# A change to a kernel

A Trainium2 kernel in raw Bass. Each change is traced through the code before it is run; then its result is given, and at the end why.

## The inputs

From the reference program:

~~~python
D_MODEL = 1024
BATCH = 1
SEQ = 256
DEPTH = 2
A_HEADS = 4
A_HEAD_DIM = 128
D_A = A_HEADS * A_HEAD_DIM
CHUNK = 128
B_GROUPS = 4
D_B = D_MODEL - D_A
B_CONV = 3
D_IN_AB = 2 * D_A + 3 * D_B
D_RNN = D_MODEL
LRU_HEADS = 8
LRU_HEAD_DIM = D_RNN // LRU_HEADS
C_CONV = 4
LRU_C = 8.0
N_GROUPS = 4
EXPERTS_PER_GROUP = 8
N_EXPERTS = N_GROUPS * EXPERTS_PER_GROUP
TOP_K = 2
D_EXPERT = 512
MOE_BLOCK = 128
N_EVEN = (DEPTH + 1) // 2
N_ODD = DEPTH // 2
EPS = 1e-6
POOL_WINDOWS = (2, 4, 8, 16)
POOL_GROUPS = len(POOL_WINDOWS)
POOL_GROUP_DIM = D_MODEL // 8
POOL_DIM = POOL_GROUPS * POOL_GROUP_DIM
POOL_WMAX = max(POOL_WINDOWS)
HEAD_DIM = 64
N_Q_HEADS = D_MODEL // 128
N_KV_HEADS = 2
GQA_GROUP = N_Q_HEADS // N_KV_HEADS
ATTN_DIM = N_Q_HEADS * HEAD_DIM
KV_DIM = N_KV_HEADS * HEAD_DIM
WINDOW = 128
BLOCK = 128
ROPE_THETA = 500000.0
ROT_DIM = HEAD_DIM // 4
N_BRANCHES = 2
IN_DIM = POOL_DIM + ATTN_DIM + 2 * KV_DIM + N_BRANCHES * D_MODEL
D_FF = 2816
def setup_inputs(seed=0):
    out = dict(first_inputs(seed))
    for name, value in second_inputs(seed + 1).items():
        if name != "x":
            out[name + "_2"] = value
    return out
def setup_inputs(seed=0):
    import zlib
    import numpy as np
    out = dict(_drawn_inputs(seed))
    spreads = {}
    factors = {'c_b_a': 8.0,
     'c_b_x': 5.849,
     'moe_b_rg': 4.089,
     'q_norm_2': 8.0,
     'k_norm_2': 8.0,
     'sinks_2': 46.118}
    for name, (base, spread) in spreads.items():
        noise = np.random.default_rng([zlib.crc32(name.encode()), seed]).standard_normal(out[name].shape)
        drawn = base * np.exp(spread * noise) if base else spread * noise
        out[name] = __import__('jax').numpy.asarray(drawn.astype(out[name].dtype))
    for name, factor in factors.items():
        out[name] = (out[name] * factor).astype(out[name].dtype)
    return out
~~~

## The kernel

This version passes the check below. Parts that the changes do not touch are left out, as marked.

~~~python
import numpy as np
import concourse.bass as bass
from concourse import mybir
from concourse.alu_op_type import AluOpType as ALU
F32 = mybir.dt.float32
I32 = mybir.dt.int32
BF16 = mybir.dt.bfloat16
F32R = mybir.dt.float32r
ACTF = mybir.ActivationFunctionType
X = mybir.AxisListType.X
P = 128
D = 1024
KD = D // P
T = 256
# ... lines 15 to 18 left out
N_GROUPS, PER_GROUP = 4, 8
N_EXP = N_GROUPS * PER_GROUP
D_EXP = 512
FE = D_EXP // P
CAP = 32
QUAD = P // CAP
QUADS = N_EXP // QUAD
D_FF = 2816
GF = 2
N_GRP = D_FF // P // GF
# ... lines 29 to 37 left out
CHUNK = 256
RING_F = KD * CHUNK
EXP_F = KD * D_EXP
WORK_F = 8912
SCRATCH_F = 10080
def constant_table():
    i = np.arange(P)
    parts = [("ident", np.eye(P)), ("ones", np.ones((P, P))), ("mean", np.full((P, P), 1.0 / D))]
# ... lines 46 to 48 left out
    parts.append(("iota", np.tile(np.arange(CAP, dtype=np.float64), (P, 1))))
    parts.append(("rank", np.tile(PER_GROUP - np.arange(PER_GROUP), (P, 1))))
# ... lines 51 to 56 left out
    parts.append(("rcount", np.tile(cnt.reshape(1, -1), (P, 1))))
# ... lines 58 to 60 left out
    where, at = {}, 0
    for name, v in parts:
        where[name] = (at, v.shape[1])
        at += v.shape[1]
    return where, np.concatenate([v for _, v in parts], axis=1).astype(np.float32)
def small_layout():
    cols = [("norm_mix_g", 2 * KD), ("norm_ffn_g", 2 * KD), ("norm_final_g", KD),
# ... lines 68 to 72 left out
    where, at = {}, 0
    for name, n in cols:
        where[name] = (at, n)
        at += n
    return where, at
def dense_chunks():
    def cols(n, l, c0, w=CHUNK):
# ... lines 80 to 119 left out
    def up(self, *event):
        self.n += self.step
        self.at[event] = self.n
        return self.sem
# ... lines 124 to 128 left out
    def wait_ge(self, signal, *event):
        value = signal.value(event)
        if self.seen.get(signal.name, 0) < value:
            self.seen[signal.name] = value
            self.e.wait_ge(signal.sem, value)
def build(nc, a, out, known):
    G, V, S, TE = nc.gpsimd, nc.vector, nc.scalar, nc.tensor
    PE, ACT, DVE, POOL, SP = (Waiting(e) for e in (nc.tensor, nc.scalar, nc.vector, nc.gpsimd, nc.sync))
    mm = nc.tensor.matmul
# ... lines 138 to 142 left out
    products = signal("products")
    rounded = signal("rounded")
    acted = signal("acted")
    remainder = signal("remainder")
    vec = signal("vec")
# ... lines 148 to 154 left out
    tail_loaded = [[signal(f"tail{x}{f}_loaded", 16) for f in range(4)] for x in range(2)]
# ... lines 156 to 158 left out
    cw, _ = constant_table()
# ... lines 160 to 168 left out
    def k_view(ap, n):
        return ap.rearrange("p (k n) -> p k n", n=n)
    consts, _ = place("consts", n_const)
    small, _ = place("small", n_small)
    xflat, _ = place("xT", KD * T)
# ... lines 174 to 176 left out
    rinv, _ = place("rinv", T + 8)
    root_inverse, rinv, of_token = rinv, rinv[:, 0:T], rinv[:, T:T + TT]
    both = [place(n, KD)[0] for n in ("gain_both", "gain_squared")]
    most_tokens, _ = place("most_tokens", 2, I32)
    zeros, _ = place("zeros", 256, F32)
    zeros = nc.alloc_sbuf_tensor_at("zeros16", [P, 512], BF16, offset=_)[:, :]
    probe, _ = place("probe", 1)
    n_route = KD * (N_GROUPS + N_EXP)
    routers, _ = place("routers", 2 * n_route)
# ... lines 186 to 197 left out
    h_both, _ = place("h_both", 2 * KD * T, F32R, lent_at + 16 * RING_F)
# ... lines 199 to 202 left out
    scratch, _ = place("scratch", SCRATCH_F, F32, ring3_at + 16 * GF * T)
    ps = nc.alloc_psum_tensor("ps", [P, 8, 512], F32)
    bank = [ps[:, b, :] for b in range(8)]
    again_done = {(l, tag): (nc.alloc_semaphore(f"pe_{tag}{l}"), nc.alloc_semaphore(f"act_{tag}{l}"),
                             nc.alloc_semaphore(f"dve_{tag}{l}"),
                             [nc.alloc_semaphore(f"matrix{s}_{tag}{l}") for s in range(RING)],
# ... lines 209 to 234 left out
    y_slots = wk(D)
    silu_g, hid, hidT = ([wk(2 * P) for _ in range(2)] for _ in range(3))
    pick, pick_g, spread = wk(TT * P), wk(TT * P), wk(T)
# ... lines 238 to 297 left out
    for key in halved:
# ... lines 299 to 301 left out
    FIRST = {"ab": ("ab", 0), "lru": ("lru", 0), "f10": ("f10", "g", 0)}
    AS_LOADED = [key for key, _, split in chunks
                 if key in [*FIRST.values()] + [("lru", 8 + c) for c in range(4)] and not split]
# ... lines 305 to 307 left out
        return key[1] in ("d", "wp", "wa") or key[0] in AS_COLUMNS and key[1] in (0, 1)
    def tile_of(ap, key, f):
        if by_rows(key):
            return ap[:, f * D:(f + 1) * D]
        return k_view(ap, CHUNK)[:, :, f * P:(f + 1) * P]
    def half_of(key, f, j):
        ap = w_halves[halves_of[key]][j][:, f * D:(f + 1) * D]
        return ap if by_rows(key) else k_view(ap, P)
# ... lines 316 to 321 left out
    before = dict(zip(STAGES, ["in"] + STAGES))
# ... lines 323 to 335 left out
    hT_free = {"lru": (products, "gather", 0, QUADS - 1, 1),
               "f10": (products, "gather", 1, QUADS - 1, 1)}
    def x_event(s, q):
# ... lines 339 to 341 left out
        return (vec, "mx", int(p[3]), QUADS - 1, q) if p.startswith("moe") else (vec, "x", p, q)
# ... lines 343 to 347 left out
        DVE.seen[vec.name] = vec.n
# ... lines 349 to 353 left out
    whole_h = view(work, 0, KD)
# ... lines 355 to 357 left out
    N_MATRIX = 2 * QUADS * RING
    LAST_PAIR = 2 * QUADS - 1
    def places(l):
# ... lines 361 to 371 left out
        last, after = {}, []
        for n, where in enumerate(taken):
            after.append(last.get(where))
            last[where] = n
        return taken, after, last
    PLACES = [places(l) for l in range(2)]
    def matrix_event(l, pr, s):
        ring, i = PLACES[l][0][pr * RING + s]
        at = {"a": 0, "b": 3, "x": 6, "w": 9}[ring] + i
        return (expert_ring + extra + further_places)[at], (matrix_loaded + extra_loaded + further_loaded)[at]
    FURTHER = [expert_ring[0:3] + expert_ring[4:6] + [extra[EXTRA[l][1][0] // 2]] for l in range(2)]
    def read_by(l, n):
        pr, s = divmod(n, RING)
        return ("gu", l, pr, s // 2) if s < 4 else ("down", l, pr)
    def last_of(l, *where):
        return read_by(l, PLACES[l][2][where])
    PT_BANK = (0, 1, 4, 5, 6, 7)
    BRANCH_BANK = ((2, 3, 0, 1), (4, 5, 6, 7))
    GATE_BANK = ((1, 3), (2, 0))
    def pe_program(_):
        emptied = [()] * 8
        def claim(b, *by):
            if emptied[b]:
                PE.wait_ge(*emptied[b])
            emptied[b] = by
        def keep_awake(n, b):
            if emptied[b]:
                PE.wait_ge(*emptied[b])
            for _ in range(n):
                mm(bank[b], zeros[:, 0:P], zeros[:, :], start=True, stop=True)
        def triple(o, w, x, start, stop, **kw):
            mm(o, w[0], x[0], start=start, stop=False, **kw)
            mm(o, w[0], x[1], start=False, stop=False, **kw)
            return mm(o, w[1], x[0], start=False, stop=stop, **kw)
        def square_mean(s, b):
            claim(b, acted, "rms", s)
            PE.wait_ge(vec, "ss", s)
            mm(bank[b][:, 0:T], C("mean"), square_sum[:, 0:T], start=True, stop=False)
            ins = mm(bank[b][:, 0:T], C("mean"), square_sum[:, T:2 * T], start=False, stop=True)
            if s in AS_COLUMNS:
                for tt in range(TT):
                    for j in range(2):
                        ins = mm(bank[b][:, T + tt:T + tt + 1], square_sum[:, j * T + tt * P:j * T + (tt + 1) * P],
                                 C("mean")[:, 0:1], start=j == 0, stop=j == 1)
            if s == "f10":
                PE.wait_ge(vec, "final_sum")
                ins = mm(bank[b][:, T:2 * T], C("mean"), final_sum, start=True, stop=True)
            ins.then_inc(products.up("ms", s), 1)
        def tile_products(key, b, ready, x=h_halves, ks=range(KD), between=None):
            w = weights(key)
            for f in range(2):
# ... lines 423 to 425 left out
                for n, k in enumerate(ks):
                    PE.wait_ge(*ready(k))
# ... lines 428 to 430 left out
        def rows_in_steps(key, b, ready, steps, x=h_halves, said=None):
            w = weights(key)
            PE.wait_ge(remainder, key, 1)
            for ks in steps:
                for f in range(2):
                    for k in ks:
                        PE.wait_ge(*ready(k))
                        ins = triple(bank[b][:, f * T:(f + 1) * T], [v[:, f, k, :] for v in w], [v[:, k, :] for v in x],
                                     f == k == 0, False, skip_group_check=True)
# ... lines 440 to 443 left out
        def split_products(key, b, s, between=None):
            w = weights(key)
            for f in range(2):
# ... lines 447 to 449 left out
                for k in range(KD):
                    PE.wait_ge(remainder, "h", s, k)
                    mm(bank[b + f], w[0][:, f, k, :], h_pairs[:, k, :], start=k == 0, stop=False)
                PE.wait_ge(remainder, key, f)
                for k in range(KD):
                    ins = mm(bank[b + f][:, 0:T], w[1][:, f, k, :], h_halves[0][:, k, :], start=False, stop=k == KD - 1)
                ins.then_inc(products.up(key, f), 1)
        def split_by_rows(key, b, s):
            w = weights(key)
            for ks in (range(6), range(6, KD)):
                for f in range(2):
                    PE.wait_ge(rounded, key, f)
                    for k in ks:
                        PE.wait_ge(remainder, "h", s, k)
                        mm(bank[b + f], w[0][:, f, k, :], h_pairs[:, k, :], start=k == 0, stop=False, skip_group_check=True)
            for f in range(2):
                PE.wait_ge(remainder, key, f)
                for k in range(KD):
                    ins = mm(bank[b + f][:, 0:T], w[1][:, f, k, :], h_halves[0][:, k, :], start=False, stop=k == KD - 1,
                             skip_group_check=True)
# ... lines 470 to 492 left out
        def project(s, first, ready, ks=range(KD), x=h_halves, steps=((0, 1, 2, 3, 4, 5), (6, 7))):
# ... lines 494 to 529 left out
        def sums_of_tokens(s, q):
            if q == 2:
                for tt in range(TT):
                    claim(5 * tt, acted, "rms", s, tt)
# ... lines 534 to 536 left out
            x = k_view(square_sum, T) if q == 2 else pair(squares_of_moe, 3)
            for tt in range(TT):
                for j in range(2):
                    ins = mm(bank[5 * tt][:, 0:1], x[:, j, tt * P:(tt + 1) * P], C("mean")[:, 0:1],
# ... lines 541 to 543 left out
        def ab():
            PE.wait_ge(vec, "zeros")
            keep_awake(16, 7)
            claim(1, acted, "v", 0)
            claim(2, acted, "v", 1)
# ... lines 549 to 553 left out
            for j, b in enumerate((3, 4, 5, 6, 7, 1, 3, 4)):
                claim(b, vec, *out_of[j])
# ... lines 556 to 559 left out
                if j == 1:
                    PE.wait_ge(vec, "ws", NA - 1)
                    claim(2, acted, "wsT")
# ... lines 563 to 565 left out
                if j == 6:
                    PE.wait_ge(vec, "ln", 1)
                    claim(0, vec, "ya", 1)
                    claim(2, vec, "ya", 3)
                    for h in range(NA):
                        for c in range(TT):
                            ins = mm(bank[h // 2 * 2][:, (h % 2) * T + c * P:(h % 2) * T + (c + 1) * P],
# ... lines 573 to 575 left out
        def lru():
            wa, wx = (k_view(slot(("lru", n))[:, 0:KD * P], P) for n in ("c_w_a", "c_w_x"))
            def gates(g):
                for m in range(2):
                    b = GATE_BANK[g % 2][m]
                    claim(b, acted, "tanh", g, m)
                    for f in range(2):
                        h = 2 * g + f
                        PE.wait_ge(vec, "xr", h)
                        ins = mm(bank[b][:, f * T:(f + 1) * T], (wa, wx)[m][:, h, :], lru_xr[:, h, :], start=True, stop=True)
                    ins.then_inc(products.up("gate", g, m), 1)
            for j, b in enumerate((0, 1, 2, 0)):
                claim(b, vec, "xr_in", j)
                if j:
                    tile_products(("lru", j), b, h_of("lru"))
                else:
                    first_products("lru", b)
# ... lines 593 to 596 left out
            for j in range(4):
# ... lines 598 to 601 left out
                claim(4 + j, vec, "scaled_gate", j)
                tile_products(("lru", 4 + j), 4 + j, h_of("lru"), between=(lambda: gates(2)) if j == 1 else None)
            project("lru", 8, lambda k: (remainder, "gy", k // 2))
        def whole_by_rows(s, first, ready, x):
            for q in range(3):
                for j in range(2):
                    key = (s, first + j)
                    w = k_view(slot(key), CHUNK)
                    PE.wait_ge(dense_loaded[place_of[key]], *key)
                    for k in ((0, 1, 2, 3), (4, 5), (6, 7))[q]:
                        PE.wait_ge(*ready(k))
                        for f in range(2):
                            ins = mm(bank[1 + j][:, f * T:(f + 1) * T], w[:, k, f * P:(f + 1) * P], x[:, k, :],
# ... lines 615 to 630 stand in the diff
                PE.wait_ge(acted, "whole", "ab", k)
                if k < 2:
                    PE.wait_ge(first_loaded)
                else:
                    PE.wait_ge(dense_loaded[place_of[key]], *key)
                for tt in range(TT):
                    ins = mm(bank[b + tt], whole_h[:, k, tt * P:(tt + 1) * P], w[:, k, :], start=k == 0, stop=False)
            ins.then_inc(products.up(key, 1), 1)
        def moe(l):
            s = f"moe{l}"
            for b in range(4):
                claim(1 + b, acted, "h_tok", l, b)
# ... lines 643 to 649 left out
            claim(7, vec, "ranked", l)
            b7 = bank[7]
            mm(b7[:, 0:N_EXP], C("before"), chosen[:, 0, :], start=True, stop=True)
            mm(b7[:, N_EXP:2 * N_EXP], C("ones"), chosen[:, 0, :], start=True, stop=False)
            mm(b7[:, N_EXP:2 * N_EXP], C("before"), chosen[:, 1, :], start=False, stop=True)
            mm(b7[:, 2 * N_EXP:3 * N_EXP], C("ones"), chosen[:, 0, :], start=True, stop=False)
            mm(b7[:, 2 * N_EXP:3 * N_EXP], C("ones"), chosen[:, 1, :], start=False, stop=True).then_inc(
                products.up("ranked", l), 1)
            PE.wait_ge(acted, "h_tok", l, 3)
            for qd in range(QUADS):
                if qd == QUADS - 1:
# ... lines 661 to 665 left out
        def gather(b):
            for k in range(4 * b, 4 * b + 4):
                for tt in range(TT):
                    ins = mm(bank[b][:, (k % 4) * P:(k % 4 + 1) * P], h_tok[:, tt * D + k * P:tt * D + (k + 1) * P],
                             pick[:, tt * P:(tt + 1) * P], start=tt == 0, stop=tt == TT - 1)
            return ins
        def gate_up(pr, m, matrix, ks=range(KD)):
            half = D_EXP // 2
            for k in ks:
                for x in range(2):
                    w = k_view(matrix[x], D_EXP)
                    for hf in range(2):
                        c = (2 * x + hf) * CAP
                        ins = mm(bank[2 + pr][c:c + CAP, m * half:(m + 1) * half],
# ... lines 680 to 694 stand in the diff
                ins = TE.transpose(bank[b][:, q * P:(q + 1) * P], src[:, q * P:(q + 1) * P], C("ident"))
            return ins
        def combine(b, q):
            for j in range(2):
                ins = mm(bank[b][:, j * T:(j + 1) * T], y_slots[:, (2 * q + j) * P:(2 * q + j + 1) * P], spread,
                         start=True, stop=True)
            return ins
        def quad(l, qd):
            PE.wait_ge(vec, "pick", l, qd)
            claim(0, acted, "xs", l, qd)
            gather(0).then_inc(products.up("gather", l, qd, 0), 1)
            claim(1, vec, "xs", l, qd)
            gather(1).then_inc(products.up("gather", l, qd, 1), 1)
            claim(5, acted, "spread", l, qd)
# ... lines 709 to 712 left out
            for pr in range(2):
                claim(2 + pr, vec, "hid", l, qd, pr)
                for m in range(2):
                    if 2 * qd + pr == LAST_PAIR and m == 1:
                        last_up(l, pr)
                        continue
                    matrix = []
                    for x in range(2):
                        where, event = matrix_event(l, 2 * qd + pr, 2 * m + x)
                        PE.wait_ge(event, l, 2 * qd + pr, 2 * m + x)
                        matrix.append(where)
                    if 2 * qd + pr + m == 0:
                        gate_up(pr, m, matrix, range(KD // 2)).then_inc(products.up("gu", l, 0, 0, "half"), 1)
                        gate_up(pr, m, matrix, range(KD // 2, KD)).then_inc(products.up("gu", l, 0, 0), 1)
                        continue
                    gate_up(pr, m, matrix).then_inc(products.up("gu", l, 2 * qd + pr, m), 1)
                PE.wait_ge(vec, "hid", l, qd, pr)
                claim(4, vec, "hidT", l, qd, pr)
# ... lines 731 to 741 stand in the diff
                    PE.wait_ge(event, l, 2 * qd + pr, 4 + x)
                    matrix.append(where)
                down_pair(pr, matrix).then_inc(products.up("down", l, 2 * qd + pr), 1)
            PE.wait_ge(acted, "y", l, qd)
            PE.wait_ge(acted, "spread", l, qd)
            for q, b in enumerate((5, 0, 1, 4)):
                if q == 2:
                    PE.wait_ge(vec, "y", l, qd)
                claim(b, vec, "mx", l, qd, q)
                combine(b, q).then_inc(products.up("comb", l, qd, q), 1)
        def last_up(l, pr):
            matrix = [matrix_event(l, LAST_PAIR, 2 + x) for x in range(2)]
            for i in range(2):
                for x in range(2):
                    PE.wait_ge(up_loaded[x][i], l)
# ... lines 757 to 771 stand in the diff
                further(l, "more", 1)
                with TE.If(most > 2 * CAP):
                    further(l, "rest", T // CAP - 2)
        def further(l, tag, passes):
            fp, fa, fv, fm, _ = again_done[l, tag]
            with TE.Fori(0, passes) as p:
                with TE.Fori(0, QUADS) as g:
                    it = p * QUADS + g
                    TE.wait_ge(fv, it * 14 + 4)
                    gather(0).then_inc(fp, 1)
# ... lines 782 to 785 left out
                    for pr in range(2):
# ... lines 787 to 793 left out
                        down_pair(pr, FURTHER[l][4:6]).then_inc(fp, 1)
                    TE.wait_ge(fa, it * 5 + 5)
                    TE.wait_ge(fv, it * 14 + 10)
                    for q, b in enumerate((5, 0, 1, 4)):
                        ins = combine(b, q)
                    ins.then_inc(fp, 1)
                    TE.wait_ge(fv, it * 14 + 14)
        def ffn(s):
            def gate_up_of(g):
                mean_in = ("g", 1) if s == "f10" else None
                for kind, b in GLU_BANK.items():
                    key = (s, kind[0], g)
                    for f in range(2):
                        claim(b + f, *((acted, "part") if key in AS_LOADED else (vec, "joined")), s, kind, g)
                    if key in AS_LOADED:
                        first_products(s, b)
                    else:
                        if (kind, g) == ("gate", 0):
                            split_by_rows(key, b, s)
                            continue
# ... lines 814 to 816 left out
            def down(g):
# ... lines 818 to 820 left out
                last = g == N_GRP - 1
                steps = [(f, k) for f in range(GF) for k in range(KD)]
                if last:
                    steps = [(f, k) for q in range(4) for f in range(GF) for k in (2 * q, 2 * q + 1)]
                    PE.wait_ge(remainder, key, 1)
                for n, (f, k) in enumerate(steps):
                    PE.wait_ge(remainder, key, f)
                    ins = triple(bank[4 + k // 2][:, (k % 2) * T:(k % 2 + 1) * T], [v[:, f, k, :] for v in w],
                                 [h[:, f * T:(f + 1) * T] for h in x], g == f == k % 2 == 0, False, skip_group_check=True)
                    if last and n % 4 == 3:
                        ins.then_inc(products.up(key, "q", n // 4), 1)
                    elif not last and k == KD - 1:
                        ins.then_inc(products.up(key, f), 1)
            gate_up_of(0)
            for g in range(1, N_GRP):
                gate_up_of(g)
                if g == 1:
                    for q in range(4):
                        claim(4 + q, vec, "x", s, q)
                down(g - 1)
            down(N_GRP - 1)
        def mix(l):
            s = f"m{l}"
            for j in range(13):
                b = 1 + j if j < 3 else 6 + j % 2
                if j < 2:
                    if j == 0:
                        claim(1, acted, "qkv", s, 0)
                        claim(2, acted, "qkv", s, 1)
# ... lines 850 to 852 left out
                elif j == 2:
                    claim(b, acted, "qkv", s, j)
# ... lines 855 to 946 left out
        if by_rows(key) and key[1] in (0, 1) or key[0][0] == "m" and key[1] == 2:
# ... lines 948 to 950 left out
        if key[1] in ("wp", "wa"):
            return "branch", key[0], int(key[1] == "wa"), 2 * key[2] + 1
        return key, f
    def act_program(_):
# ... lines 955 to 960 left out
        def hi(key, halves=(0, 1)):
            ACT.wait_ge(dense_loaded[place_of[key]], *key)
            for f in halves:
                if held_before[key]:
                    ACT.wait_ge(products, *used(held_before[key], f))
                if key[0] in ("lru", "f10"):
                    where = ("b", halves_of[key]) if halves_of[key] < 2 else ("w", 1)
                    ACT.wait_ge(products, *last_of(0 if key[0] == "lru" else 1, *where))
                S.copy(half_of(key, f, 0), tile_of(slot(key), key, f)).then_inc(rounded.up(key, f), 1)
# ... lines 970 to 986 left out
        def whole(s, ks=range(KD)):
            for k in ks:
# ... lines 989 to 991 left out
                S.activation(whole_h[:, k, :], xT[:, k, :], ACTF.Copy, scale=GAIN[s][:, k:k + 1]).then_inc(
# ... lines 993 to 1004 left out
        def ab():
# ... lines 1006 to 1026 left out
            S.copy(wsT.rearrange("p h t -> p (h t)"), bank[2]).then_inc(acted.up("wsT"), 1)
# ... lines 1028 to 1038 left out
            for q in (0, 2, 1, 3):
                ACT.wait_ge(products, ("ab", 9), *(("rows", q) if q < 3 else (1,)))
                ACT.wait_ge(vec, *(("yb", q - 2) if q > 1 else ("ya", 2 * q + 1)))
                S.copy(pair(h_halves[0], q), pair(ab_y, q)).then_inc(rounded.up("y", q), 1)
# ... lines 1043 to 1054 left out
        def lru():
# ... lines 1056 to 1108 left out
            for g in range(4):
                ACT.wait_ge(vec, "gy", g)
                ACT.wait_ge(products, ("lru", 7), 1)
                S.copy(pair(h_halves[0], g), pair(lru_gate, g)).then_inc(rounded.up("gy", g), 1)
            project("lru", 8, [("lru", 10), ("lru", 11)])
        def moe(l):
# ... lines 1115 to 1133 left out
            for qd in range(QUADS):
                if qd == QUADS - 1:
# ... lines 1136 to 1142 left out
        def quad(l, qd):
            ACT.wait_ge(products, "gather", l, qd, 0)
            if qd:
                ACT.wait_ge(products, "gu", l, 2 * qd - 1, 1)
            S.copy(xs[:, 0:4, :].rearrange("p k c -> p (k c)"), bank[0]).then_inc(acted.up("xs", l, qd), 1)
            ACT.wait_ge(products, "pickT", l, qd)
            if qd:
                ACT.wait_ge(products, "comb", l, qd - 1, 3)
            S.copy(spread, bank[5][:, 0:T]).then_inc(acted.up("spread", l, qd), 1)
            for pr in range(2):
                ACT.wait_ge(products, "gu", l, 2 * qd + pr, 1)
# ... lines 1154 to 1162 stand in the diff
                S.wait_ge(vec.sem, vec.value(("mx", l, QUADS - 2, 3)))
                further(l, "more", 1)
                with S.If(most > 2 * CAP):
                    further(l, "rest", T // CAP - 2)
        def further(l, tag, passes):
            fp, fa, fv, _, _ = again_done[l, tag]
            with S.Fori(0, passes) as p:
                with S.Fori(0, QUADS) as g:
                    it = p * QUADS + g
                    S.wait_ge(fp, it * 10 + 1)
                    S.copy(xs[:, 0:4, :].rearrange("p k c -> p (k c)"), bank[0]).then_inc(fa, 1)
                    S.wait_ge(fp, it * 10 + 3)
                    S.copy(spread, bank[5][:, 0:T]).then_inc(fa, 1)
# ... lines 1176 to 1179 left out
                    S.copy(y_slots[:, 0:512], bank[6]).then_inc(fa, 1)
                    S.wait_ge(fv, it * 14 + 14)
        def ffn(s):
            if s == "f10":
                whole(s)
# ... lines 1185 to 1189 left out
            def part(kind, n):
                b = GLU_BANK[kind]
                ACT.wait_ge(products, (s, kind[0], n), 1)
                if (s, kind, n) == ("f10", "gate", 0):
                    ins = S.copy(silu_f[0], bank[b])
                else:
                    if n > (s == "f10" and kind == "gate"):
                        ACT.wait_ge(vec, "joined", s, kind, n - 1)
                    ins = S.copy(two(part_f[kind]), ps[:, b:b + 2, T:2 * T])
# ... lines 1199 to 1202 left out
            def hid_hi(n):
# ... lines 1204 to 1206 left out
                S.copy(hid_halves[n % 2][0], hid_f[n % 2]).then_inc(rounded.up("hid", s, n), 1)
            last = N_GRP - 1
# ... lines 1209 to 1218 left out
            for n in range(1, N_GRP):
# ... lines 1220 to 1222 left out
                hi((s, "d", n) if n == last else (s, "g", n + 1))
                silu(n)
                part("up", n)
                if n < last:
# ... lines 1227 to 1263 left out
        def mix(l):
# ... lines 1265 to 1305 left out
            for b in (0, 2, 4):
                ACT.wait_ge(products, "pT", s, b)
                S.copy(pT[:, 4 * b * P:4 * (b + 1) * P], bank[PT_BANK[b]]).then_inc(acted.up("pT", s, b), 1)
            hi((s, "wa", 0))
            for q in range(2):
                ACT.wait_ge(products, "oT", s)
                S.copy(oT[0][:, 2 * q:2 * q + 2, :], two(bank[4 + q])).then_inc(rounded.up("oT", s, q), 1)
            hi((s, "wa", 1))
            hi((s, 13))
            for q in range(4):
# ... lines 1316 to 1318 left out
                S.copy(pair(y_halves[0], q), pair(merged, q)).then_inc(rounded.up("merged", s, q), 1)
# ... lines 1320 to 1329 left out
    def dve_program(_):
        def lo(key, halves=(0, 1)):
# ... lines 1332 to 1569 left out
        def route(l):
# ... lines 1571 to 1585 left out
            for tt in range(TT):
                ins = V.tensor_tensor(k_view(chosen[:, tt, :], PER_GROUP), k_view(rest_of[:, tt, of_groups], PER_GROUP),
# ... lines 1588 to 1595 left out
            seq(V.scalar_tensor_tensor(posm, k_view(bank[7][:, 0:TT * N_EXP], N_EXP), 1.0, chosen, ALU.add, ALU.mult))
            seq(V.tensor_scalar(posm, posm, -1.0, None, ALU.add))
        def weigh(l):
# ... lines 1599 to 1607 left out
            seq(V.tensor_tensor(first, first, bc(col_of[5], N_EXP), ALU.mult))
            seq(V.tensor_tensor(second, second, bc(col_of[4], N_EXP), ALU.mult))
            seq(V.tensor_tensor(first, first, second, ALU.add))
            seq(V.tensor_tensor(gates, first, chosen, ALU.mult), "gates", l)
        def count(l):
            V.tensor_reduce(col_of[6][:, 0], bank[7][:, 2 * N_EXP:3 * N_EXP], X, ALU.max).then_inc(vec.up("ranked", l), 1)
            DVE.wait_ge(vec, "ranked", l)
            seq(V.tensor_copy(most_tokens[:, l:l + 1], col_of[6][:, 0]), "flag", l)
        def moe(l):
            route(l)
            for qd in range(QUADS):
                if qd == QUADS - 1:
# ... lines 1620 to 1626 left out
        def picks(es, tt):
            iota = C("iota").unsqueeze(1).to_broadcast([P, QUAD, CAP])
            slot_of = posm[:, tt, es].unsqueeze(2).to_broadcast([P, QUAD, CAP])
            return V.tensor_tensor(k_view(pick[:, tt * P:(tt + 1) * P], CAP), slot_of, iota, ALU.is_equal)
        def picks_of_gates(es, tt):
            gate_of = gates[:, tt, es].unsqueeze(2).to_broadcast([P, QUAD, CAP])
            return V.tensor_tensor(k_view(pick_g[:, tt * P:(tt + 1) * P], CAP), k_view(pick[:, tt * P:(tt + 1) * P], CAP),
# ... lines 1634 to 1639 left out
        def quad(l, qd):
            if qd:
                DVE.wait_ge(products, "pickT", l, qd - 1)
            es = slice(qd * QUAD, (qd + 1) * QUAD)
# ... lines 1644 to 1653 left out
            DVE.wait_ge(products, "gather", l, qd, 1)
            if qd:
                DVE.wait_ge(products, "gu", l, 2 * qd - 1, 1)
            V.tensor_copy(xs[:, 4:8, :].rearrange("p k c -> p (k c)"), bank[1]).then_inc(vec.up("xs", l, qd), 1)
            for pr in range(2):
                DVE.wait_ge(acted, "silu", l, qd, pr)
                if qd:
                    DVE.wait_ge(products, "hidT", l, qd - 1, pr)
                hid_of(pr).then_inc(vec.up("hid", l, qd, pr), 1)
                DVE.wait_ge(products, "hidT", l, qd, pr)
# ... lines 1664 to 1673 stand in the diff
                    DVE.wait_ge(vec, "mx", l, qd - 1, q)
                add_quad(b, q).then_inc(vec.up("mx", l, qd, q), 1)
        def again(l, most):
            with V.If(most > CAP):
                V.wait_ge(vec.sem, vec.value(("mx", l, QUADS - 2, 3)))
                further(l, "more", 1)
                with V.If(most > 2 * CAP):
                    further(l, "rest", T // CAP - 2)
                    places_back(l, "rest", T // CAP - 2)
                places_back(l, "more", 1)
        def places_back(l, tag, passes):
            shift = again_done[l, tag][4]
            V.tensor_scalar(posm, posm, float(passes * CAP), None, ALU.add).then_inc(shift, 1)
            V.wait_ge(shift, passes + 1)
        def further(l, tag, passes):
            fp, fa, fv, _, shift = again_done[l, tag]
            with V.Fori(0, passes) as p:
                V.tensor_scalar(posm, posm, -float(CAP), None, ALU.add).then_inc(shift, 1)
                V.wait_ge(shift, p + 1)
                V.sem_inc(turns, 1)
                with V.Fori(0, QUADS) as g:
                    it = p * QUADS + g
# ... lines 1696 to 1703 left out
                    for pr in range(2):
# ... lines 1705 to 1707 left out
                        V.tensor_copy(hidT[pr], bank[4][:, 0:2 * P]).then_inc(fv, 1)
                    V.wait_ge(fp, it * 10 + 9)
                    V.tensor_copy(y_slots[:, 512:1024], bank[7]).then_inc(fv, 1)
                    V.wait_ge(fp, it * 10 + 10)
                    for q, b in enumerate((5, 0, 1, 4)):
# ... lines 1713 to 1737 left out
        def ffn(s):
# ... lines 1739 to 1767 left out
            last = N_GRP - 1
# ... lines 1769 to 1840 left out
        def softmax(s, blk):
            l = int(s[1])
            nm, mx, sk, sm = (stat[:, 8 * i:8 * i + 8] for i in range(4))
# ... lines 1844 to 1978 left out
    def sp_program(_):
# ... lines 1980 to 1982 left out
        def first_load():
            half = 2 * CHUNK * KD // 4
            load(dense_ring[0][:, 0:half], a["dense"][0][:, 0:half], first_loaded)
            dense_loaded[0].n += 16
            sync.dma_start(dense_ring[0][:, half:], a["dense"][0][:, half:]).then_inc(dense_loaded[0].sem, 16)
# ... lines 1988 to 2007 left out
        def matrix(l, pr, s):
            dst, event = matrix_event(l, pr, s)
            sync.dma_start(dst, matrix_source(l, pr, s)).then_inc(event.up(l, pr, s), 16)
        def piece(l, n, i, parts, said_by=None):
# ... lines 2012 to 2016 left out
        def experts(l, first, last):
            for n in range(first, last):
                old = PLACES[l][1][n]
                if old == 0:
                    for i in range(2):
                        SP.wait_ge(products, "gu", l, 0, 0, *(() if i else ("half",)))
# ... lines 2023 to 2047 left out
        def again(l, most):
            with sync.If(most > CAP):
                sync.wait_ge(vec.sem, vec.value(("mx", l, QUADS - 2, 3)))
# ... lines 2051 to 2053 left out
        def further(l, tag, passes):
            fp, fa, fv, fm, _ = again_done[l, tag]
# ... lines 2056 to 2058 left out
            with sync.Fori(0, passes) as p:
                with sync.Fori(0, QUADS) as g:
                    it = p * QUADS + g
# ... lines 2062 to 2071 left out
        for i in range(2):
            c = slice(i * KD * T // 2, (i + 1) * KD * T // 2)
# ... lines 2074 to 2085 left out
        for l in range(2):
            last = order.index(("ab", 13) if l == 0 else ("lru", 11)) + 1
            for i, n in enumerate(range(done, last)):
# ... lines 2089 to 2093 left out
            done = last
            n = 4
            for i, both in enumerate(EXTRA[l]):
                for d in both:
                    old = [k for k in order[:last] if place_of[k] == d][-1]
# ... lines 2099 to 2119 left out
        for q in range(4):
            SP.wait_ge(vec, "x", "f21", q)
            c = slice(q * 2 * T, (q + 1) * 2 * T)
# ... lines 2123 to 2131 left out
WEIGHTS = ["moe_w_gate", "moe_w_up", "moe_w_down"]
def lay_out(inputs):
    f = lambda n: np.asarray(inputs[n])
    col = lambda v: np.moveaxis(v.reshape(*v.shape[:-1], v.shape[-1] // P, P), -1, 0).reshape(P, -1)
    row = lambda v: np.broadcast_to(v.reshape(1, -1), (P, v.size))
    parts = [col(f(n)) for n in ("norm_mix_g", "norm_ffn_g", "norm_final_g", "b_conv_w", "c_conv_w", "c_conv_b",
                                 "c_b_a", "c_b_x", "c_lambda", "ln_ffn1_2", "ln_mix_2", "ln_ffn2_2", "pool_scale_2",
                                 "a_ln_g")]
    of_tiles = lambda v: v.reshape(-1, P, v.shape[1]).swapaxes(0, 1).reshape(P, -1)
    moe_b = np.concatenate([f("moe_b_rg"), f("moe_b_re")], axis=1)
    parts += [row(v) for v in (f("a_ws_b"), moe_b, f("q_norm_2"), f("k_norm_2"), f("sinks_2"))]
    small = np.ascontiguousarray(np.concatenate(parts, axis=1))
# ... lines 2144 to 2151 stand in the diff
    chunks = dense_chunks()
    dense = np.zeros((len(chunks), P, RING_F), np.float32)
    for i, (_, layout, _) in enumerate(chunks):
        v = layout(lambda n, l: f(n)[l])
        dense[i, :, :v.shape[1]] = v
    arrays["dense"] = dense
    return {n: np.ascontiguousarray(v) for n, v in arrays.items()}
def make(arrays, new_core):
    values = {}
    for _ in range(2):
        nc = new_core()
        aps = {n: nc.dram_tensor("in_" + n, v.shape, mybir.dt.from_np(v.dtype), kind="ExternalInput").ap()
               for n, v in arrays.items()}
# ... lines 2165 to 2167 left out
def kernel(**inputs):
    import concourse.bacc as bacc
    from concourse.bass_utils import run_bass_kernel_spmd
    arrays = lay_out(inputs)
    nc = make(arrays, lambda: bacc.Bacc("TRN2", target_bir_lowering=False, num_devices=1, dynamic_dma_scratch_size=128))
    r = run_bass_kernel_spmd(nc, [{"in_" + n: v for n, v in arrays.items()}], core_ids=[0])
    return r.results[0]["out"].reshape(P, KD, T).transpose(2, 1, 0).reshape(1, T, D)
~~~

## The check

Each version is built for the chip and then run in the instruction-level simulator with its race detector on. The run must end, and the outputs must be finite and agree with the reference within bounds. A version can fail by a data race, a semaphore race, a deadlock, NaN or inf, wrong values, a read of memory that it has not written, or a refusal by the build. The simulator fills memory that was never written with NaN and refuses most reads of bytes that still belong to an earlier tile.

## Change 1, to the kernel above

~~~diff
--- before.py
+++ after.py
@@ -615,16 +615,18 @@
                                      start=k == f == 0, stop=False, skip_group_check=True)
                             if k == KD - 1:
                                 ins.then_inc(products.up(key, f), 1)
-        def as_loaded(key, b, ready, x):
+        def first_products(s, b):
+            key = FIRST[s]
             w = k_view(slot(key), CHUNK)
             PE.wait_ge(dense_loaded[place_of[key]], *key)
-            for f in range(2):
-                for k in range(KD):
-                    PE.wait_ge(*ready(k))
-                    ins = mm(bank[b][:, f * T:(f + 1) * T], w[:, k, f * P:(f + 1) * P], x[:, k, :], start=k == 0, stop=k == KD - 1)
-                ins.then_inc(products.up(key, f), 1)
-        def first_products(s, b):
-            as_loaded(FIRST[s], b, lambda k: (acted, "whole", s, k), whole_h)
+            for ks in (range(6), range(6, KD)):
+                for f in range(2):
+                    for k in ks:
+                        PE.wait_ge(acted, "whole", s, k)
+                        ins = mm(bank[b][:, f * T:(f + 1) * T], w[:, k, f * P:(f + 1) * P], whole_h[:, k, :], start=k == f == 0,
+                                 stop=False, skip_group_check=True)
+                    if k == KD - 1:
+                        ins.then_inc(products.up(key, f), 1)
         def first_token_products(key, b):
             w = k_view(slot(key), 2 * CHUNK)
             for k in range(KD // 2):
@@ -680,15 +682,17 @@
                                  xs[:, k, (2 * pr + x) * CAP:(2 * pr + x + 1) * CAP],
                                  w[:, k, hf * half:(hf + 1) * half], start=k == 0, stop=k == KD - 1)
             return ins
-        def down_pair(pr, matrix, fs=range(FE), ns=range(2)):
-            for n in ns:
-                for f in fs:
-                    for x in range(2):
-                        w = k_view(matrix[x], D)
-                        c = (f % 2) * P + x * 2 * CAP + (f // 2) * CAP
-                        r0 = (2 * pr + x) * CAP
-                        ins = mm(bank[6 + n][r0:r0 + CAP, :], hidT[pr][:, c:c + CAP],
-                                 w[:, f, n * 512:(n + 1) * 512], start=f == 0, stop=f == FE - 1)
+        def down_columns(pr, matrix, b, cols, parts):
+            for f in range(FE):
+                for x in range(2):
+                    w = matrix[x].rearrange("p (q f n) -> p q f n", f=FE, n=CHUNK)
+                    c = (f % 2) * P + x * 2 * CAP + (f // 2) * CAP
+                    r0 = (2 * pr + x) * CAP
+                    ins = mm(bank[b][r0:r0 + CAP, cols], hidT[pr][:, c:c + CAP], w[:, parts, f, :], start=f == 0, stop=f == FE - 1)
+            return ins
+        def down_pair(pr, matrix):
+            for n in range(2):
+                ins = down_columns(pr, matrix, 6 + n, slice(0, 512), slice(2 * n, 2 * n + 2))
             return ins
         def transposes(b, src):
             for q in range(2):
@@ -731,11 +735,12 @@
                 transposes(4, hid[pr]).then_inc(products.up("hidT", l, qd, pr), 1)
                 PE.wait_ge(vec, "hidT", l, qd, pr)
                 if pr == 0:
-                    claim(6, acted, "y", l, qd)
-                    claim(7, vec, "y", l, qd)
+                    last = qd == QUADS - 1
+                    claim(6, acted, "y", l, qd, *((1,) if last else ()))
+                    claim(7, *((acted, "y", l, qd, 3) if last else (vec, "y", l, qd)))
                 if 2 * qd + pr == LAST_PAIR:
                     last_down(l, pr)
-                    continue
+                    return
                 matrix = []
                 for x in range(2):
                     where, event = matrix_event(l, 2 * qd + pr, 4 + x)
@@ -757,15 +762,21 @@
                 ins = gate_up(pr, 1, [where for where, _ in matrix], range(i * KD // 2, (i + 1) * KD // 2))
             ins.then_inc(products.up("gu", l, LAST_PAIR, 1), 1)
         def last_down(l, pr):
-            matrix = [matrix_event(l, LAST_PAIR, 4 + x) for x in range(2)]
-            for f in range(FE):
+            matrix = [matrix_event(l, LAST_PAIR, 4 + x)[0] for x in range(2)]
+            for i in range(4):
                 for x in range(2):
-                    PE.wait_ge(tail_loaded[x][f], l)
-                if f < FE - 1:
-                    down_pair(pr, [where for where, _ in matrix], [f])
-            for n in range(2):
-                down_pair(pr, [where for where, _ in matrix], [FE - 1], [n]).then_inc(
-                    products.up("down", l, LAST_PAIR, *(("half",) if n == 0 else ())), 1)
+                    PE.wait_ge(tail_loaded[x][i], l)
+                down_columns(pr, matrix, 6 + i // 2, slice(i % 2 * CHUNK, (i % 2 + 1) * CHUNK), i).then_inc(
+                    products.up("down", l, LAST_PAIR, *((i,) if i < 3 else ())), 1)
+                if i:
+                    last_combine(l, i - 1)
+            last_combine(l, 3)
+        def last_combine(l, q):
+            b = (5, 0, 1, 4)[q]
+            PE.wait_ge(acted, "y", l, QUADS - 1, q)
+            PE.wait_ge(acted, "spread", l, QUADS - 1)
+            claim(b, vec, "mx", l, QUADS - 1, q)
+            combine(b, q).then_inc(products.up("comb", l, QUADS - 1, q), 1)
         def again(l, most):
             with TE.If(most > CAP):
                 TE.wait_ge(vec.sem, vec.value(("mx", l, QUADS - 2, 3)))
@@ -1154,9 +1165,15 @@
                 if qd:
                     ACT.wait_ge(vec, "hid", l, qd - 1, pr)
                 silu_of(pr).then_inc(acted.up("silu", l, qd, pr), 1)
-            ACT.wait_ge(products, "down", l, 2 * qd + 1, *(("half",) if qd == QUADS - 1 else ()))
             if qd:
                 ACT.wait_ge(products, "comb", l, qd - 1, 3)
+            if qd == QUADS - 1:
+                for q in range(4):
+                    ACT.wait_ge(products, "down", l, LAST_PAIR, *((q,) if q < 3 else ()))
+                    S.copy(y_slots[:, q * CHUNK:(q + 1) * CHUNK],
+                           bank[6 + q // 2][:, q % 2 * CHUNK:(q % 2 + 1) * CHUNK]).then_inc(acted.up("y", l, qd, q), 1)
+                return
+            ACT.wait_ge(products, "down", l, 2 * qd + 1)
             S.copy(y_slots[:, 0:512], bank[6]).then_inc(acted.up("y", l, qd), 1)
         def again(l, most):
             with S.If(most > CAP):
@@ -1664,10 +1681,11 @@
                 if qd:
                     DVE.wait_ge(products, "down", l, 2 * (qd - 1) + pr)
                 V.tensor_copy(hidT[pr], bank[4][:, 0:2 * P]).then_inc(vec.up("hidT", l, qd, pr), 1)
-            DVE.wait_ge(products, "down", l, 2 * qd + 1)
-            if qd:
-                DVE.wait_ge(products, "comb", l, qd - 1, 3)
-            V.tensor_copy(y_slots[:, 512:1024], bank[7]).then_inc(vec.up("y", l, qd), 1)
+            if qd < QUADS - 1:
+                DVE.wait_ge(products, "down", l, 2 * qd + 1)
+                if qd:
+                    DVE.wait_ge(products, "comb", l, qd - 1, 3)
+                V.tensor_copy(y_slots[:, 512:1024], bank[7]).then_inc(vec.up("y", l, qd), 1)
             for q, b in enumerate((5, 0, 1, 4)):
                 DVE.wait_ge(products, "comb", l, qd, q)
                 if qd:
@@ -2144,8 +2162,11 @@
     arrays = {"x": of_tiles(f("x").reshape(T, D).T), "consts": constant_table()[1], "small": small}
     for n in WEIGHTS:
         v = f(n)
-        v = v.reshape(2 * N_EXP, -1, P, v.shape[-1]).swapaxes(1, 2).reshape(2 * N_EXP, P, EXP_F)
-        arrays[n] = v
+        if n == "moe_w_down":
+            v = v.reshape(2 * N_EXP, FE, P, 4, CHUNK).transpose(0, 2, 3, 1, 4)
+        else:
+            v = v.reshape(2 * N_EXP, -1, P, v.shape[-1]).swapaxes(1, 2)
+        arrays[n] = v.reshape(2 * N_EXP, P, EXP_F)
     arrays["a_ws"] = f("a_ws")[0].swapaxes(0, 1).reshape(P, -1)
     arrays["routers"] = np.concatenate([of_tiles(np.concatenate([f("moe_w_rg")[l], f("moe_w_re")[l]], axis=1))
                                         for l in range(2)], axis=1)
~~~

### Trace

1. Hunks, in order.
 - `first_products` absorbs `as_loaded`. It runs k 0..5 then 6..7, with both f in bank b, and reads the loaded slot and `whole_h`.
 - `down_columns` replaces the body of `down_pair`. Weights are viewed as (q f n); it writes banks 6 and 7 at rows r0.
 - In PE `quad`, the last-quad claims of 6 and 7 name ACT events, and `continue` becomes `return`.
 - `last_down` makes four column pieces, i → bank 6 + i//2, interleaved with the new `last_combine`.
 - ACT `quad` makes four copies into `y_slots` for the last quad. DVE `quad` drops its copy there.
 - `lay_out` reorders `moe_w_down`.

2. `first_products`, flags. `start=k == f == 0` is true only for the first matmul. On (f=1, k=0) the bits of columns 256..511 are clear, because the Trainium skill's PSUM page says `first_mm` clears the whole bank in the quadrants written. That matmul therefore overwrites, and the later ones add. The sequence is f0 k0..5, f1 k0..5, f0 k6,7, f1 k6,7, so each half gets all eight k. The event `products.up(key, f)` fires at k=7 for each f. The printed reader, `ACT.wait_ge(products, (s, kind[0], n), 1)`, waits for f=1 before copying the bank. The lru reader's lines are left out.

3. Weight layout. The source is now [expert, P, q, f, n] with q 4, FE 4, n 256, so one quarter is 4·256 = 1024 elements and the whole is 4096 = `EXP_F`. The view `"p (q f n) -> p q f n"` matches. Entry (p, q, f, n) is row f·128+p, column q·256+n. The old quarter was one f with 1024 columns, so a piece keeps its size and byte range while its meaning becomes a column quarter. Piece i waits `tail_loaded[x][i]`, and `w[:, i, f, :]` lies wholly in quarter i. `piece` itself is left out, but its byte ranges need not change.

4. `down_pair`, ordinary quads. For n=0 the parts are 0:2, giving a [128, 2, 256] moving operand of 512 elements into bank 6 columns 0..511; n=1 takes parts 2:4 into bank 7. Output columns equal q·256+n, and 512 fp32 fit one bank. The output is one dim of 512 against two dims of 256; whether the builder requires equal dims is not printed. `further` calls `down_pair(pr, FURTHER[l][4:6])`, which fits the new signature.

5. Hid columns. For f=3, x=1: c = 128 + 64 + 32 = 224, as before. For pr=1 the rows are r0 = 64 and 96, one quadrant per x, so each x's own start flag at f=0 covers its own quadrant.

6. Events. ACT issues `("y", l, 7, q)` for q 0..3. PE waits these in `last_combine`, and the claims name q=1 for bank 6 and q=3 for bank 7. The copies q=0,1 read bank 6 and q=2,3 read bank 7, so those are the right last readers. The plain `("y", l, 7)` on acted and on vec disappears. Its printed waits, `PE.wait_ge(acted, "y", l, qd)` and `PE.wait_ge(vec, "y", l, qd)`, sit after the `return`, so the last quad never reaches them. The old "half" event's one printed wait in ACT is gone as well.

7. `y_slots`. ACT waits `"comb", l, qd - 1, 3` before overwriting. `combine(b, q)` reads columns 2q·128 to (2q+2)·128, exactly the 256 of copy q, after `PE.wait_ge(acted, "y", l, QUADS - 1, q)`. DVE no longer writes it in this quad. Every column has a writer before its reader.

8. Could this cycle? PE order is down 0, down 1, comb 0, down 2, comb 1, down 3, comb 2, comb 3. ACT copy q needs only down q, and DVE `add_quad` needs comb q. Comb 0 needs copy 0, which needs down 0. Each dependency points backwards, so no cycle appears. Comb 3 into bank 4 claims against `vec "hidT"` of pr=1, which PE has already waited for.

9. Banks during the last down, layer 0. Suspicion: does ACT read a bank while PE writes its other half?
 - PE i=0: waits `tail_loaded[0][0]` and `[1][0]`, writes bank 6 columns 0:256 on partitions 64..127, and increments ("down", 0, 15, 0).
 - PE i=1: waits `tail_loaded[x][1]` only, then writes bank 6 columns 256:512 on the same partitions. `last_combine(l, i - 1)`, which holds the wait on acted y 0, comes after this write.
 - ACT q=0: `ACT.wait_ge(products, "down", l, LAST_PAIR, *((q,) if q < 3 else ()))` passes after piece 0, and the copy reads `bank[6][:, 0:256]` on all 128 partitions.

 The ACT read starts from piece 0's increment, and PE's piece 1 starts from the same point or from its load. No wait of PE on copy 0 precedes piece 1, and no wait of ACT on piece 1 precedes copy 0. The two share bank 6 in quadrants 2 and 3. The columns are disjoint, but the Trainium skill's PSUM page says a TensorE write and a ScalarE read on one bank and quadrant collide even at disjoint columns, without arbitration. Nothing closes this one.

10. Same question for the other pieces. Piece 2 writes bank 7 after comb 0, while ACT may copy q=1 from bank 6: different banks. Piece 3 writes bank 7 columns 256:512 with only tail waits and the wait on y 1 inside comb 1, while ACT copies q=2 from bank 7 columns 0:256 after down 2. That is the same conflict again. Both repeat for layer 1.

11. What the old text did at this place: "half" was raised after n=0, when bank 6 was complete, and PE then wrote bank 7 while ACT read bank 6. The removed split by whole banks kept the engines apart; the new split by 256 columns cuts inside a bank. Data values would survive an ordering check by address, since the columns are disjoint and piece 1's `start` clears bits only. The fault is therefore the conflict itself rather than an overwritten sum.

12. Weighing. Layout, flags, events, `y_slots` and the wait graph close on printed lines. The unordered pair is ACT's copy 0 against PE's piece 1 in bank 6, repeated in bank 7 and in both layers. It exists on every run, as no semaphore separates the pair; actual overlap in time depends on when each tail piece arrives. The remaining doubt is whether the detector judges PSUM by bank or by bytes. The forecast is a PSUM bank conflict, first met in bank 6 in the last quad of layer 0.

Verdict before the run: it fails with a data race (chance of passing: 36 in 100).

### Result

The version failed with a data race.

~~~text
PsumBankConflict: PSUM bank conflict (core 0): Activation READ(ps) and the earlier PE WRITE(ps) both use PSUM bank 6, partitions 64-95, and nothing orders them: the earlier instruction is PE instruction #2210 and engine Activation is only synchronized with PE instructions through #2203.
Prior Instruction I-3064 :  PE Matmult out=[dt.float32@ps_set+265472:[[4096, 32], [1, 256]]] in=[dt.float32@dense_ring_62_set+1792:[[12288, 128], [1, 256]], dt.float32@work_53_set+7584:[[8912, 128], [1, 32]]] start_tensor_calc=False stop_tensor_calc=True tile_size=(128, 32) tile_position=(0, 64) 
Current Instruction I-14062 : ACT TensorCopy wait:S[products]>=158 out=[dt.float32@work_53_set+5120:[[8912, 128], [1, 256]]] in=[dt.float32@ps_set+3072:[[4096, 128], [1, 256]]]  update:S[acted]++1
~~~

## Trying a fix

Step 9 found it: PE #2210 is piece 1's `f=3, x=0` matmul, ACT's read at 3072 is copy 0, and #2203 ends piece 0. Step 10's bank 7 pair matches. Alternating banks lets the existing `last_combine` waits order each reuse; pair 0's layout and bank 6's claim must follow.

~~~diff
--- before.py
+++ after.py
@@ -691,4 +691,6 @@
                     ins = mm(bank[b][r0:r0 + CAP, cols], hidT[pr][:, c:c + CAP], w[:, parts, f, :], start=f == 0, stop=f == FE - 1)
             return ins
+        def down_piece(pr, matrix, i):
+            return down_columns(pr, matrix, 6 + i % 2, slice(i // 2 * CHUNK, (i // 2 + 1) * CHUNK), i)
         def down_pair(pr, matrix):
             for n in range(2):
@@ -737,5 +739,5 @@
                 if pr == 0:
                     last = qd == QUADS - 1
-                    claim(6, acted, "y", l, qd, *((1,) if last else ()))
+                    claim(6, acted, "y", l, qd, *((2,) if last else ()))
                     claim(7, *((acted, "y", l, qd, 3) if last else (vec, "y", l, qd)))
                 if 2 * qd + pr == LAST_PAIR:
@@ -747,5 +749,10 @@
                     PE.wait_ge(event, l, 2 * qd + pr, 4 + x)
                     matrix.append(where)
-                down_pair(pr, matrix).then_inc(products.up("down", l, 2 * qd + pr), 1)
+                if qd == QUADS - 1:
+                    for i in range(4):
+                        ins = down_piece(pr, matrix, i)
+                else:
+                    ins = down_pair(pr, matrix)
+                ins.then_inc(products.up("down", l, 2 * qd + pr), 1)
             PE.wait_ge(acted, "y", l, qd)
             PE.wait_ge(acted, "spread", l, qd)
@@ -767,5 +774,5 @@
                 for x in range(2):
                     PE.wait_ge(tail_loaded[x][i], l)
-                down_columns(pr, matrix, 6 + i // 2, slice(i % 2 * CHUNK, (i % 2 + 1) * CHUNK), i).then_inc(
+                down_piece(pr, matrix, i).then_inc(
                     products.up("down", l, LAST_PAIR, *((i,) if i < 3 else ())), 1)
                 if i:
@@ -1172,5 +1179,5 @@
                     ACT.wait_ge(products, "down", l, LAST_PAIR, *((q,) if q < 3 else ()))
                     S.copy(y_slots[:, q * CHUNK:(q + 1) * CHUNK],
-                           bank[6 + q // 2][:, q % 2 * CHUNK:(q % 2 + 1) * CHUNK]).then_inc(acted.up("y", l, qd, q), 1)
+                           bank[6 + q % 2][:, q // 2 * CHUNK:(q // 2 + 1) * CHUNK]).then_inc(acted.up("y", l, qd, q), 1)
                 return
             ACT.wait_ge(products, "down", l, 2 * qd + 1)
~~~

Pieces now go to banks 6, 7, 6, 7. Combine 0 waits for copy 0 before piece 2, and combine 1 for copy 1 before piece 3, so no copy meets a write to its bank. Both pairs and ACT use one mapping, and bank 6's claim names copy 2. The remaining risk is a left-out writer that relied on combine 0 following every down product; it counts for less than the closed conflict. Chance of passing: 85 in 100.

The patched version passed the check.

The pass confirms that alternating banks closes the reported conflict in the simulator; the patched version was not run on a chip. The patch cures the fault and adds no PE wait: the waits in `last_combine` already stood before pieces 2 and 3. It gives up the two 512-column products of pair 0 in the last quad, now 32 matmuls instead of 16. The try says that bank 6's claim must follow, and that goes too far: `last_combine(l, 3)` waits for copy 3 on the same `acted` counter before bank 6 is next claimed, so `wait_ge` emits no wait there whether the claim names copy 1 or copy 2. That hunk only keeps the claim true to the last reader, and it was not tested alone.

## Why change 1 failed

The rule is the message's own, bank and partitions with nothing ordering the two engines, and it agrees with the Trainium skill's PSUM page. Before the change, "half" was raised only when bank 6 was complete, and PE went on in bank 7. A chip would be harmed whenever the two overlap: that page measures this pairing colliding at disjoint columns, with an error raised and mostly wrong data in the colliding reads.

The trace in hindsight. The forecast was right. Step 9 decided it: no wait of PE on copy 0 stands before piece 1. Step 12's doubt, whether the detector judges "by bank or by bytes", is settled: by bank and partitions, since the columns were disjoint. Step 4's doubt about a 512-column output against two dims of 256 is settled for this builder: the patched version keeps `slice(0, 512), slice(2 * n, 2 * n + 2)` in the ordinary quads. The second conflict of step 10, piece 3 against copy 2 in bank 7, was not run to; in the patched version copy 2 reads bank 6 while piece 3 writes bank 7. Step 2 left the lru reader open and step 3 `piece`, both on left-out lines.

To carry over. When a change splits a PSUM result into smaller pieces that are signalled and copied out early, check that each later piece written by TensorE lies in another bank or quadrant than a copy that may still be reading, or that a wait on either side orders the two; disjoint columns of one bank do not separate them.
